# Two gated attention layers and two hybrid attention, state-space and feed-forward layers

A Trainium2 kernel in raw Bass, and a series of changes to it. Each change is traced through the code, then its result is given.

`build_schedule` makes one list, `sc.steps`, and every engine walks that list in its own block and issues its part of each step. Weights arrive in chunks: SP loads them into three `raw` slots, the scalar engine copies each half to `hi`, the vector engine writes `lo` as `raw` minus `hi`, and the tensor engine multiplies into two pairs of PSUM banks, with four more banks as scratch. The residual stream stays in `h`; it is multiplied by a gain into `quarter` buffers, transposed into `xT`, and its norm factors come from `square`, `meansq` and `newton` steps through `sumsq` and `rms`. Order between engines comes from one semaphore per step kind and engine, which counts finished steps (finished halves, for the splits of a chunk) and is awaited by `ended` or by a direct wait, and from separate semaphores for input DMAs, set-up and finished parts of a chunk's product.

## The inputs

The reference program's inputs, by name, type and shape:

~~~text
x: float32 [1, 256, 1024]
norm_g: float32 [2, 1024]
w_in_a: float32 [1, 1024, 2304]
sinks_a: float32 [1, 16]
w_in_b: float32 [1, 1024, 2560]
w_out: float32 [2, 1024, 1024]
final_g: float32 [1024]
positions_2: int32 [1, 256]
norm_mix_2: float32 [2, 1024]
w_in_2: float32 [2, 1024, 3344]
conv_w_2: float32 [2, 4, 1536]
conv_b_2: float32 [2, 1536]
dt_bias_2: float32 [2, 16]
a_log_2: float32 [2, 16]
d_skip_2: float32 [2, 16]
ssm_norm_2: float32 [2, 1024]
w_out_2: float32 [2, 1536, 1024]
norm_ffn_2: float32 [2, 1024]
w_gate_2: float32 [2, 1024, 2816]
w_up_2: float32 [2, 1024, 2816]
w_down_2: float32 [2, 2816, 1024]
final_norm_2: float32 [1024]
~~~

## The kernel

This version passes the check below. Parts that the changes do not touch are left out, as marked.

~~~python
import math
from contextlib import ExitStack
import numpy as np
import concourse.bass as bass
from concourse import mybir
F32 = mybir.dt.float32
F32R = mybir.dt.float32r
BF16 = mybir.dt.bfloat16
I32 = mybir.dt.int32
ALU = mybir.AluOpType
ACT = mybir.ActivationFunctionType
AXX = mybir.AxisListType.X
S, D, P = 256, 1024, 128
M = S // P
KD = D // P
HD = 64
NEG = -1e30
EPS = 1e-5
SCALE = HD ** -0.5
FF = 2816
KF = FF // P
UPW = 256
NUP = FF // UPW
SSM = 1024
CONV = SSM + 512
NST = 128
SH = 16
NCT = CONV // P
RAW, SPLIT = 3, 3
SETUP_AT = 4
AHEAD = 2
CH = 8 * 272
NSCR = 4
QC = 3 * P
C_ID, C_U, C_CT = 0, P, 2 * P
C_COS, C_SIN, C_INV = C_CT + QC, C_CT + QC + 2 * HD, C_CT + QC + 4 * HD
C_KEEP = C_INV + 8
C_MASK = C_KEEP
C_SEL = C_MASK + 3 * QC + P
C_ALL = C_SEL + 32
M_SCAN, M_SEL = 3 * QC, 3 * QC + P
def constants():
# ... lines 43 to 71 left out
class Step:
    def __init__(self, kind, i, *, loads=None, outs=None, needs=None, first=None, last=None, size=None,
                 buf=None, before=None, src=None, dst=None, k0=None, m=None, n=None, u=None, g=None, j=None,
                 t=None, q=None, bank=None, banks=None, obank=None, block=None, gain=None, added=None,
# ... lines 76 to 92 left out
    def __init__(self, at, before):
        self.at, self.before, self.freed = at, before, None
class Schedule:
    def __init__(self):
        self.steps, self.count, self.blocks, self.banks = [], {}, [], []
        self.parts, self.quarters, self.gains = 0, [], []
        self.soon, self.filled, self.added, self.turned, self.oturned = [], {}, {}, {}, {}
        self.heads, self.loaded, self.mult_flips, self.plain_flips = 0, 0, 0, 0
    def step(self, kind, **of):
        s = Step(kind, self.count.get(kind, 0), **of)
        self.count[kind] = s.i + 1
        self.steps.append(s)
        return s
    def bank(self):
        n = len(self.banks)
        b = Bank(n % NSCR, self.banks[n - NSCR] if n >= NSCR else None)
        assert b.before is None or b.before.freed is not None, "a bank is taken before it is freed"
        self.banks.append(b)
        return b
    def block(self, width):
        g = len(self.blocks)
        b = {"pair": g % 2, "width": width, "before": self.blocks[g - 2] if g >= 2 else None,
             "evac": [None, None], "ready": [None, None]}
        self.blocks.append(b)
        return b
    def goes_on(self, work=()):
        if self.soon:
            self.soon.pop(0)()
        for f in work:
            f()
    def chunk(self, loads, outs, needs, first, last, beside=()):
        order = [(b, wd, ts, m) for b, wd, ts in outs for m in range(M)]
        s = self.step("chunk", loads=loads, outs=order, needs=needs, first=first, last=last,
                      size=sum(x[0] for x in loads))
        self.goes_on(beside)
        assert self.step("rest", of=s).i == s.i
        if last:
            for b, _, _, m in order[:-1]:
                self.parts += 1
                b["ready"][m] = ("part", self.parts)
            order[-1][0]["ready"][M - 1] = ("chunk_tensor", s.i + 1)
        return s
    def quarter(self, kind, **of):
        n = len(self.quarters)
        s = self.step(kind, buf=n % 2, before=self.quarters[n - 2] if n >= 2 else None, **of)
        self.quarters.append(None)
        return s
    def turn(self, src, dst, k0, m):
        b = self.bank()
        s = self.step("turn", src=src, dst=dst, k0=k0, m=m, bank=b)
        b.freed = (s, "vector")
        self.quarters[self.quarters.index(None)] = s
        return s
    def gain(self, src):
        if src is not None:
            self.loaded += 1
        g = {"src": src, "i": len(self.gains), "loaded": self.loaded, "users": [], "made": None}
        self.gains.append(g)
        return g
def attention(sc, n):
    a = sc.att
    if 2 <= n <= a["heads"] + 1:
        b = sc.bank()
        s = sc.step("flip", head=n - 2, att=a, bank=b, p=a["base"] + n - 2,
                    n=len(a["flip"]) + (sc.mult_flips if a["kind"] == "h" else sc.plain_flips))
        b.freed = (s, "vector" if a["kind"] == "h" else "scalar")
        a["flip"].append(s)
# ... lines 160 to 174 left out
def add(sc, block, n, m):
    block["evac"][m] = sc.added[n, m] = sc.step("added", n=n, m=m, block=block)
def times_gain(sc, n, m):
    gain = sc.gain_now
    s = sc.quarter("gained", n=n, m=m, gain=gain, added=sc.added.get((n, m)))
    gain["users"].append(s)
    sc.filled[n, m] = s
def turn_x(sc, n, *ms):
    for m in ms or range(M):
        sc.turned[n, m] = sc.turn(sc.filled[n, m], "x", 4 * n, m)
def squares(sc, n):
    for m in range(M):
        sc.step("square", n=n, m=m, added=sc.added.get((n, m)))
def factor(sc, what):
    a = sc.step("meansq", what=what, of=sc.count["square"])
    sc.rstd = sc.step("newton", what=what, before=a)
def norm_goes_on(sc, mid):
    def second_half():
        turn_x(sc, 1, 0)
        if not mid:
            squares(sc, 0)
    def factors():
        turn_x(sc, 1, 1)
        if mid:
            squares(sc, 0)
            squares(sc, 1)
            factor(sc, "first")
            normed_residual(sc, "mid")
            squares(sc, 0)
            squares(sc, 1)
            factor(sc, "both")
        else:
            squares(sc, 1)
            factor(sc, "h")
    sc.soon += [second_half, factors]
def normed_residual(sc, what):
    for m in range(M):
        s = sc.step("final", m=m, what=what, gain=sc.gain_now, rstd=sc.rstd)
        for n in range(2):
            sc.added[n, m] = s
def project_chunk(sc, w, cols, ks, block, first, last, beside=(), then=()):
    src = [(len(ks) * cw, (w, c0, cw, ks)) for c0, cw in cols]
    width = sum(cw for _, cw in cols)
    outs = [(block, width, [("x", k, i * width) for i, k in enumerate(ks)])]
    need = [[sc.turned[n, m] for n in range(2) if 4 * n in ks] for m in range(M)]
    sc.chunk(src, outs, need, first, last, beside)
    sc.goes_on(then)
def halves(sc, w, cols, a=(), b=(), c=()):
    blk = sc.block(sum(cw for _, cw in cols))
    project_chunk(sc, w, cols, [0, 1, 2, 3], blk, True, False, a, b)
    project_chunk(sc, w, cols, [4, 5, 6, 7], blk, False, True, c)
    return blk
def out_product(sc, w, kt, beside, mid=False):
    bs = [sc.block(512), sc.block(512)]
    c = 0
    for k0 in range(0, kt, 4):
        ks = list(range(k0, k0 + 4))
        end = k0 + 4 == kt
        for n in range(2):
            need = [[sc.oturned[k0 // 4, m]] for m in range(M)]
            def begin(n=n):
                if n == 0:
                    add(sc, bs[0], 0, 0)
                    times_gain(sc, 0, 0)
                else:
                    turn_x(sc, 0, 0)
                    add(sc, bs[1], 1, 0)
                    times_gain(sc, 1, 0)
            between, after = beside.get(c, ((), ()))
            if end:
                between = list(between) + [begin]
            sc.chunk([(4 * 512, (w, n * 512, 512, ks))],
                     [(bs[n], 512, [("o", k, i * 512) for i, k in enumerate(ks)])],
                     need, k0 == 0, end, between)
            sc.goes_on(after)
            c += 1
            if end:
                if n:
                    turn_x(sc, 0, 1)
                add(sc, bs[n], n, 1)
                times_gain(sc, n, 1)
    norm_goes_on(sc, mid)
def evacs(sc, b, kind, **of):
    for m in range(M):
        b["evac"][m] = sc.step(kind, m=m, block=b, rstd=sc.rstd, **of)
    return b["evac"][1]
def turn_keys(sc, a, kr):
    for t in range(a["nkv"] // 2):
        bk = sc.bank()
        s = sc.step("turn_k", t=t, rope=kr, bank=bk)
        bk.freed = (s, "scalar")
        a["tk"].append(s)
def turn_queries(sc, a, j, rq):
    for t in range(2):
        bk = sc.bank()
        s = sc.step("turn_q", j=j, t=t, rope=rq, bank=bk)
        bk.freed = (s, "scalar")
        a["tq"].append(s)
def fill_gates(sc, a, half, z):
    es = sc.step("sink", att=a, half=half) if a["kind"] == "a" else None
    den = sc.step("den", att=a, half=half, es=es, oev=a["oev"][4 * half + 3])
    a["gates"][half] = [sc.quarter("gate" if half and m else "pool_gate", att=a, half=half, m=m, z=z, den=den) for m in range(M)]
def turn_gates(sc, a, half, *ms):
    for m in ms or range(M):
        sc.oturned[half, m] = sc.turn(a["gates"][half][m], "o", 4 * half, m)
def new_attention(sc, which, heads, nkv):
    if sc.heads:
        count_flips(sc)
    a = sc.att = {"kind": which, "heads": heads, "nkv": nkv, "scores": [], "flip": [], "pv": [], "oev": [],
                  "base": sc.heads, "tk": [], "tq": [], "gates": {}}
    sc.heads += heads
    return a
def count_flips(sc):
    if sc.att["kind"] == "h":
        sc.mult_flips += len(sc.att["flip"])
    else:
        sc.plain_flips += len(sc.att["flip"])
def mixer_ab(sc, which, w_in, w_out, nkv, mid=False):
    kvw = nkv * HD
    a = new_attention(sc, which, 16, nkv)
    def att(*ns):
        return [lambda n=n: attention(sc, n) for n in ns]
    kv = [(D, 2 * kvw)]
    b = halves(sc, w_in, [(0, 512)])
    ev = evacs(sc, b, "ev_q", j=0, kind_of=which)
    rq0 = sc.step("pool_rope" if nkv > 2 else "rope_q", j=0, kind_of=which, ev=ev)
    if nkv == 2:
        b = sc.block(2 * kvw)
        project_chunk(sc, w_in, kv, list(range(KD)), b, True, True)
    else:
        b = halves(sc, w_in, kv)
    ev = evacs(sc, b, "ev_kv", nkv=nkv, dt=None)
    kr = sc.step("rope_k", nkv=nkv, kind_of=which, ev=ev)
    if sc.heads == 16:
        bk = sc.bank()
        s = sc.step("taps", bank=bk)
        bk.freed = (s, "scalar")
    b = halves(sc, w_in, [(512, 512)], (), [lambda: turn_queries(sc, a, 0, rq0)], [lambda: turn_keys(sc, a, kr)])
    ev = evacs(sc, b, "ev_q", j=1, kind_of=which)
    rq1 = sc.step("pool_rope", j=1, kind_of=which, ev=ev)
    sc.goes_on(att(0))
    def queries():
        turn_queries(sc, a, 1, rq1)
        if mid:
            sc.step("mid_load", before=a["tq"][-1])
    b = halves(sc, w_in, [(D + 2 * kvw, 512)], att(1, 2), att(3, 4), [queries] + att(5, 6))
    za = evacs(sc, b, "ev_z", j=0, kind_of=which)
    sc.goes_on(att(7, 8))
    if mid:
        sc.gain_now = sc.gain(None)
        sc.gain_now["made"] = sc.step("mid_gain")
    b = halves(sc, w_in, [(D + 2 * kvw + 512, 512)], att(9, 10) + [lambda: fill_gates(sc, a, 0, za)], att(11, 12),
               att(13, 14))
    zb = evacs(sc, b, "ev_z", j=1, kind_of=which)
    sc.goes_on([lambda: turn_gates(sc, a, 0)] + att(15, 16))
    out_product(sc, w_out, KD, {
        0: (att(17, 18) + [lambda: fill_gates(sc, a, 1, zb)], ()),
        1: ([lambda: turn_gates(sc, a, 1, 0)], [lambda: turn_gates(sc, a, 1, 1)])}, mid)
def hybrid(sc, layer, w, last_gain):
    a = new_attention(sc, "h", 8, 2)
    w_in, q0, kv0, z0, x0, dt0 = w["in"], 0, 512, 768, 1792, 3328
    scan = {}
    def att(*ns):
        return [lambda n=n: attention(sc, n) for n in ns]
    def conv(j, u):
        bk = sc.bank()
        s = sc.step("conv", j=j, u=u, bank=bk, ev=scan["ev", j], layer=layer,
                    conv=scan["silu", j - 1] if j else None)
        bk.freed = (s, "vector")
        scan["conv", j] = s
    def conv_silu(j):
        scan["silu", j] = sc.step("conv_silu", j=j, layer=layer, conv=scan["conv", j])
    def evac_x(b, j):
        scan["ev", j] = evacs(sc, b, "ev_x", j=j, conv=scan["conv", j - 1] if j else None)
    def back(j):
        b1, b2 = sc.bank(), sc.bank()
        s = sc.step("xback", j=j, banks=(b1, b2), conv=scan["silu", j + 1], sums=scan["sums"])
        b1.freed = b2.freed = (s, "scalar")
        scan["xback", j] = s
    def bback():
        b1, b2 = sc.bank(), sc.bank()
        s = sc.step("bback", banks=(b1, b2), conv=scan["silu", 0])
        b1.freed = b2.freed = (s, "scalar")
        scan["bback"] = s
    def sums():
        bk = sc.bank()
        scan["sums"] = sc.step("sums", bank=bk, before=scan["soft3"])
        bk.freed = (scan["sums"], "vector")
    def decay(g, m, i):
        bk = sc.bank()
        s = sc.step("decay", q=i, mg=(m, g), bank=bk, sums=scan["sums"], bback=scan["bback"])
        bk.freed = (s, "scalar")
        scan["decay", g, m, i] = s
    def state(g):
        bk = sc.bank()
        s = sc.step("state", g=g, bank=bk, xback=scan["xback", g], bback=scan["bback"])
        bk.freed = (s, "scalar")
        scan["state", g] = s
    def scanned(g, m):
        yb = sc.bank()
        for i in range(2):
            last = sc.step("diag", q=i, m=m, g=g, bank=yb, decay=scan["decay", g, m, i], xback=scan["xback", g])
        ob = None
        if m == 1:
            ob = sc.bank()
            last = sc.step("off", g=g, bank=ob, state=scan["state", g])
        y = sc.step("join", m=m, g=g, bank=yb, obank=ob, last=last, z=scan["z", g], xback=scan["xback", g])
        yb.freed = (y, "vector")
        if ob:
            ob.freed = (y, "vector")
    def group_norm(g):
        ra = sc.step("meansq", what="y", g=g, of=sc.count["join"])
        rb = sc.step("newton", what="y", g=g, before=ra)
        scan["y", g] = []
        for m in range(M):
            s = sc.quarter("ynorm", m=m, g=g, rstd=rb, gain=scan["gain"])
            scan["gain"]["users"].append(s)
            scan["y", g].append(s)
    def turn_y(g, *ms):
        for m in ms or range(M):
            sc.oturned[1 + g, m] = sc.turn(scan["y", g][m], "o", 4 + 4 * g, m)
    def do(f, *x):
        return [lambda: f(*x)]
    b = halves(sc, w_in, [(q0, 512)])
    ev = evacs(sc, b, "ev_q", j=0, kind_of="h")
    rq = sc.step("rope_q", j=0, kind_of="h", ev=ev)
    b = sc.block(272)
    project_chunk(sc, w_in, [(kv0, 256), (dt0, 16)], list(range(8)), b, True, True)
    ev = evacs(sc, b, "ev_kv", nkv=2, dt=layer)
    kr = sc.step("rope_k", nkv=2, kind_of="h", ev=ev)
    def soft(n):
        before = scan.get(f"soft{n - 1}")
        scan[f"soft{n}"] = sc.step(f"soft{n}", layer=layer, ev=ev, before=before)
    b = halves(sc, w_in, [(x0 + SSM, 512)], do(turn_queries, sc, a, 0, rq) + do(soft, 1),
               do(turn_keys, sc, a, kr) + do(soft, 2), att(0) + do(soft, 3))
    evac_x(b, 0)
    sc.goes_on(att(1))
    b = halves(sc, w_in, [(x0, 512)], att(2) + do(sums), do(conv, 0, 0) + att(3), att(4) + do(conv, 0, 1))
    evac_x(b, 1)
    sc.goes_on(att(5) + do(conv_silu, 0))
    b = halves(sc, w_in, [(x0 + 512, 512)], att(6), do(conv, 1, 0) + att(7), att(8) + do(conv, 1, 1))
    evac_x(b, 2)
    sc.goes_on(att(9) + do(conv_silu, 1))
    scan["gain"] = sc.gain(("ssm_norm", layer))
    b = halves(sc, w_in, [(z0, 512)], att(10) + do(fill_gates, sc, a, 0, None), do(conv, 2, 0) + do(bback),
               do(back, 0) + do(conv, 2, 1))
    scan["z", 0] = evacs(sc, b, "ev_z", j=0, kind_of="h")
    sc.goes_on(do(conv_silu, 2) + do(turn_gates, sc, a, 0))
    b = halves(sc, w_in, [(z0 + 512, 512)], do(decay, 0, 0, 0) + do(decay, 0, 0, 1) + do(state, 0),
               do(back, 1) + do(scanned, 0, 0), do(decay, 0, 1, 0) + do(decay, 0, 1, 1))
    scan["z", 1] = evacs(sc, b, "ev_z", j=1, kind_of="h")
    sc.goes_on(do(scanned, 0, 1) + do(group_norm, 0))
    def next_gain():
        sc.gain_now = sc.gain(("norm_ffn", layer))
    out_product(sc, w["out"], 12, {
        0: (do(decay, 1, 0, 0) + do(state, 1), do(decay, 1, 0, 1)),
        1: (do(scanned, 1, 0) + do(turn_y, 0, 0), do(turn_y, 0, 1) + do(decay, 1, 1, 0) + do(decay, 1, 1, 1)),
        2: (do(scanned, 1, 1) + do(group_norm, 1) + do(next_gain), ()),
        3: (do(turn_y, 1, 0), do(turn_y, 1, 1))})
    pend = None
    hturn = []
    for u in range(NUP):
        b = sc.block(2 * UPW)
        for half in range(2):
            ks = list(range(4 * half, 4 * half + 4))
            sc.chunk([(4 * UPW, (w["gate"], u * UPW, UPW, ks)), (4 * UPW, (w["up"], u * UPW, UPW, ks))],
                     [(b, 2 * UPW, [("x", k, i * 2 * UPW) for i, k in enumerate(ks)])],
                     [[sc.turned[half, m]] for m in range(M)], half == 0, half == 1)
            sc.goes_on()
            if half == 0 and pend is not None:
                hturn.append(sc.turn(pend, "h", 2 * pend.u, 0))
                pend = None
# ... lines 447 to 453 left out
        def first_block_ends():
            for m in range(M):
                add(sc, b0, 0, m)
            for m in range(M):
                if layer == 0:
                    times_gain(sc, 0, m)
# ... lines 460 to 463 left out
    if layer == 0:
        add(sc, b1, 1, 0)
        turn_x(sc, 0)
        add(sc, b1, 1, 1)
        for m in range(M):
            times_gain(sc, 1, m)
        norm_goes_on(sc, False)
    else:
        squares(sc, 0)
        for m in range(M):
            add(sc, b1, 1, m)
        squares(sc, 1)
        factor(sc, "h")
        normed_residual(sc, "end")
def build_schedule(w):
    sc = Schedule()
    sc.gain_now = sc.gain(("norm_g", 0))
    for m in range(M):
        times_gain(sc, 0, m)
    turn_x(sc, 0)
    sc.step("begin")
    for m in range(M):
        times_gain(sc, 1, m)
    turn_x(sc, 1)
    sc.soon += [lambda: squares(sc, 0), lambda: (squares(sc, 1), factor(sc, "h"))]
    sc.gain_now = sc.gain(("norm_g", 1))
    mixer_ab(sc, "a", w["in_a"], w["out0"], 2)
    mixer_ab(sc, "b", w["in_b"], w["out1"], 4, True)
    hybrid(sc, 0, w["h"][0], ("norm_mix", 1))
    hybrid(sc, 1, w["h"][1], ("final", 0))
    return sc
def due(s):
    if s.kind == "begin":
        return [(0, 0), (0, 1)]
    if s.i < 2:
        return {("chunk", 0): [(1, 0), (1, 1)], ("rest", 0): [(2, 0)],
                ("chunk", 1): [(2, 1), (3, 0)], ("rest", 1): [(3, 1)]}[s.kind, s.i]
    return [(s.i + AHEAD, 0 if s.kind == "chunk" else 1)]
def half_of(c, half):
    return slice(half * c.size // 2, (half + 1) * c.size // 2)
PARTS = {
# ... lines 505 to 511 left out
    "soft1": ("vector", "scalar"), "soft2": ("vector", "scalar"), "soft3": ("vector",),
    "sums": ("tensor", "vector", "scalar"), "conv": ("tensor", "scalar", "vector"), "conv_silu": ("scalar",),
    "bback": ("tensor", "scalar"), "xback": ("tensor", "scalar", "gpsimd"), "state": ("tensor", "scalar"),
    "decay": ("tensor", "scalar", "vector"), "diag": ("tensor",), "off": ("tensor",),
    "join": ("vector", "scalar"), "ynorm": ("vector",), "final": ("vector",),
}
def build(nc, t):
    def w3(ap):
        return ap.rearrange("(k p) n -> p k n", p=P)
# ... lines 521 to 528 left out
    def at(name, shape, dt, where=None):
        size = math.prod(shape[1:]) * (2 if dt == BF16 else 4)
        size = -(-size // 32) * 32
        if where is None:
            where = place[0]
            place[0] += size
        else:
            at.end = max(at.end, where + size)
        return nc.alloc_sbuf_tensor_at(name, shape, dt, offset=where), where + size
    def keep(name, shape, dt=F32):
        return at(name, shape, dt)[0]
# ... lines 540 to 586 left out
        def put(name, shape, dt=F32, where=None):
            x, e = at(f"{tag}_{name}", shape, dt, p[0] if where is None else where)
            b[name + "_at"] = (p[0] if where is None else where)
            if where is None:
                p[0] = e
            b[name] = x
            return e
# ... lines 594 to 646 left out
    psum = [nc.alloc_psum_tensor(f"bank{i}", [P, 512], F32) for i in range(8)]
    sem = {}
    for kind, who in PARTS.items():
        for e in who:
            sem[kind, e] = nc.alloc_semaphore(f"{kind}_{e}")
    raw_in = [nc.alloc_semaphore(f"raw_in{i}") for i in range(RAW)]
    part_done = nc.alloc_semaphore("part_done")
    x_in = nc.alloc_semaphore("x_in")
    const_in = nc.alloc_semaphore("const_in")
    masks_in = nc.alloc_semaphore("masks_in")
    sinks_in = nc.alloc_semaphore("sinks_in")
    small_in = nc.alloc_semaphore("small_in")
    mid_in = nc.alloc_semaphore("mid_in")
    x_first = nc.alloc_semaphore("x_first")
    gain_in = nc.alloc_semaphore("gain_in")
    setup_dve = nc.alloc_semaphore("setup_vector")
    setup_act = nc.alloc_semaphore("setup_scalar")
    out_done = nc.alloc_semaphore("out_done")
    chain = {e: nc.alloc_semaphore(f"chain_{e}") for e in ("vector", "scalar", "gpsimd")}
    links = {"vector": 0, "scalar": 0, "gpsimd": 0}
    def ended(eng, step, who):
        eng.wait_ge(sem[step.kind, who], step.i + 1)
    def freed(eng, bank):
        if bank.before is not None:
            step, who = bank.before.freed
            if step.kind == "flip":
                eng.wait_ge(sem["flip", who], step.n + 1)
            else:
                ended(eng, step, who)
        return psum[4 + bank.at]
    def ready(eng, block, m):
        name, v = block["ready"][m]
        eng.wait_ge(part_done if name == "part" else sem["chunk", "tensor"], v)
        return psum[2 * block["pair"] + m]
    def link(eng, who, ins):
        links[who] += 1
        ins.then_inc(chain[who], 1)
        eng.wait_ge(chain[who], links[who])
    def norm_parts(s):
        if s.what == "y":
            g = slice(2 * s.g, 2 * s.g + 2)
            return rmy[:, 0, g], rmy[:, 1, g], rmy[:, 2, g], newt[:, 1 + s.g, :]
        return sumsq, rms[:, 0, :], rms[:, 2 if s.what == "first" else 1, :], newt[:, 0, :]
    def spread(ap, shape):
        return ap.broadcast_to(shape)
    arrived, total = {}, [0] * RAW
    for c in chunks:
        total[c.i % RAW] += 16 * len(c.loads)
        arrived[c.i] = total[c.i % RAW]
    NSMALL = 6
    program = ExitStack()
    blk = program.enter_context(nc.Block())
    @blk.sync
    def _(sp):
        with nc.allow_non_contiguous_dma("small rows and weights by columns"):
            x = t["x"][0].rearrange("(m p) d -> p m d", p=P)
            sp.dma_start(cst[:, 0:P], t["cst"][:, 0:P]).then_inc(const_in, 16)
            sp.dma_start(h[:, :, 0:512], x[:, :, 0:512]).then_inc(x_first, 16)
            def load(c):
                slot = raw[c.i % RAW]
                if c.i >= RAW:
                    sp.wait_ge(sem["chunk", "vector"], 2 * (c.i - RAW + 1))
                off = 0
                for n, (size, (wt, c0, cw, ks)) in enumerate(c.loads):
                    src = wt[:, ks[0]:ks[-1] + 1, c0:c0 + cw]
                    if len(c.loads) == 1:
                        dst = slot[:, 0:size].rearrange("p (k n) -> p k n", n=cw)
                    else:
                        full = c.size // len(ks)
                        dst = slot[:, 0:c.size].rearrange("p (k n) -> p k n", n=full)[:, :, off:off + cw]
                        off += cw
                    sp.dma_start(dst, src).then_inc(raw_in[c.i % RAW], 16)
            load(chunks[0])
            sp.dma_start(h[:, :, 512:D], x[:, :, 512:D]).then_inc(x_in, 16)
            load(chunks[1])
            load(chunks[2])
            for s in sc.steps:
                if s.kind == "chunk" and s.i + RAW < len(chunks):
                    load(chunks[s.i + RAW])
            for i in range(M):
                sp.wait_ge(sem["final", "vector"], M + i + 1)
                sp.dma_start(t["out"][0, i * P:(i + 1) * P, :], h[:, i, :]).then_inc(out_done, 16)
            sp.wait_ge(out_done, 16 * M)
    @blk.tensor
    def _(pe):
        def transpose(out, in_):
            return nc.tensor.transpose(out, in_, ident)
        pe.wait_ge(const_in, 16)
        for s in sc.steps:
            if s.kind in ("chunk", "rest"):
# ... lines 737 to 742 left out
                r = c.i % SPLIT
                per = len(c.outs) // 2
                for n, (b, wd, ts, m) in enumerate(c.outs[half * per:(half + 1) * per]):
                    if c.first and b["before"]:
                        e = b["before"]["evac"][m]
                        ended(pe, e, "vector" if e.kind in ("added", "ev_up") else "scalar")
# ... lines 749 to 775 left out
            elif s.kind == "turn_k":
                B = A if s.rope.kind_of != "h" else Hb
# ... lines 778 to 784 left out
            elif s.kind == "turn_q":
                B = A if s.rope.kind_of != "h" else Hb
# ... lines 787 to 793 left out
            elif s.kind == "scores":
                a, hd = s.att, s.head
                B = Hb if a["kind"] == "h" else A
# ... lines 797 to 807 left out
            elif s.kind == "flip":
                a = s.att
                B = Hb if a["kind"] == "h" else A
# ... lines 811 to 816 left out
            elif s.kind == "pv":
                a, hd = s.att, s.head
                B = Hb if a["kind"] == "h" else A
# ... lines 820 to 837 left out
            elif s.kind == "conv":
                ended(pe, s.ev, "scalar")
                bank = freed(pe, s.bank)
                for i in range(2):
                    for m in range(M):
                        c0 = (2 * s.u + i) * P
                        last = transpose(bank[:, (2 * i + m) * P:(2 * i + m + 1) * P], Hb["xin"][:, m, c0:c0 + P])
                last.then_inc(sem["conv", "tensor"], 1)
            elif s.kind == "bback":
                ended(pe, s.conv, "scalar")
# ... lines 848 to 855 left out
                for g in range(2):
                    last = transpose(bank[:, g * P:(g + 1) * P], ct[:, 8 + g, 0:P])
                last.then_inc(sem["bback", "tensor"], 1)
            elif s.kind == "xback":
                ended(pe, s.conv, "scalar")
# ... lines 861 to 865 left out
            elif s.kind == "state":
                ended(pe, s.xback, "gpsimd")
                ended(pe, s.bback, "scalar")
                bank = freed(pe, s.bank)
                nc.tensor.matmul(bank[:, :], Hb["bt"][:, s.g, :], Hb["xgd"][:, s.g * 512:(s.g + 1) * 512],
# ... lines 871 to 882 left out
            elif s.kind == "diag":
# ... lines 884 to 886 left out
                for i in range(4):
                    hh = 8 * s.g + 4 * (s.q % 2) + i
                    c0 = (4 * (s.q % 2) + i) * HD
                    last = nc.tensor.matmul(bank[:, c0:c0 + HD], Hb[f"MT{s.decay.i % 2}"][:, i, :],
                                            Hb["xg"][:, s.m, hh * HD:(hh + 1) * HD], start=True, stop=True)
                last.then_inc(sem["diag", "tensor"], 1)
            elif s.kind == "off":
                ended(pe, s.state, "scalar")
                bank = freed(pe, s.bank)
                nc.tensor.matmul(bank[:, :], Hb["cT"][:, 10 + s.g, P:S], Hb["st"][:, s.g * 512:(s.g + 1) * 512],
                                 start=True, stop=True).then_inc(sem["off", "tensor"], 1)
    @blk.scalar
    def _(act):
        def split(c, half):
            if half == 0:
                act.wait_ge(raw_in[c.i % RAW], arrived[c.i])
            if half == 0 and c.i >= SPLIT:
                act.wait_ge(sem["chunk", "tensor"], c.i - SPLIT + 1)
            cols = half_of(c, half)
            nc.scalar.activation(hi[c.i % SPLIT][:, cols], raw[c.i % RAW][:, cols], ACT.Copy)\
              .then_inc(sem["chunk", "scalar"], 1)
        def done(ins, s):
            ins.then_inc(sem[s.kind, "scalar"], 1)
        def load_small():
            act.dma_start(cst[:, P:C_KEEP], t["cst"][:, P:C_KEEP]).then_inc(const_in, 16)
            act.dma_start(sinks[:, 0, :], t["sinks_a"][0].partition_broadcast(P)).then_inc(sinks_in, 16)
            with nc.allow_non_contiguous_dma("a column of positions"):
# ... lines 914 to 922 left out
        def square_sum(x, out, s):
            if junked:
                ended(act, junked[-1], "scalar")
            done(nc.scalar.activation(junk[:, :], x, ACT.Square, accum_out=out), s)
            junked.append(s)
        for s in sc.steps:
            if s.kind in ("begin", "chunk", "rest"):
                if s.kind == "rest" and s.i == 0:
                    load_small()
                if s.kind == "chunk" and s.i == SETUP_AT:
                    act.wait_ge(setup_dve, 2)
                    nc.scalar.activation(sine[:, :, :, :], angle[:, :, :, :], ACT.Sin).then_inc(setup_act, 1)
                    nc.scalar.activation(small[:, :, 1, :], small[:, :, 1, :], ACT.Exp).then_inc(setup_act, 1)
                for i, half in due(s):
                    if i < len(chunks):
                        split(chunks[i], half)
            elif s.kind == "turn":
                act.wait_ge(sem["turn", "tensor"], s.i + 1)
                bank = psum[4 + s.bank.at]
                if s.dst == "h":
                    out = hT[0][:, s.k0:s.k0 + 2, :].rearrange("p k t -> p (k t)")
                    done(nc.scalar.activation(out, bank[:, :], ACT.Copy), s)
                else:
                    dst = (xT if s.dst == "x" else oT)[0]
                    done(nc.scalar.activation(dst[:, s.k0:s.k0 + 4, s.m * P:(s.m + 1) * P],
                                              bank[:, :].rearrange("p (k t) -> p k t", k=4), ACT.Copy), s)
            elif s.kind == "square":
                if s.added is not None:
                    ended(act, s.added, "vector")
                elif s.m == 0:
                    act.wait_ge(x_in if s.n else x_first, 16)
                square_sum(h[:, s.m, s.n * 512:(s.n + 1) * 512], sumsq[:, 2 * s.m + s.n:2 * s.m + s.n + 1], s)
            elif s.kind == "ev_kv":
                ended(act, s.rstd, "vector")
                bank = ready(act, s.block, s.m)
                B = Hb if s.dt is not None else A
                rs = rms[:, 1, s.m:s.m + 1]
                kw = s.nkv * HD
                nc.scalar.activation(B["k"][:, s.m, 0:s.nkv, :], bank[:, 0:kw].rearrange("p (g d) -> p g d", d=HD),
                                     ACT.Copy, scale=rs)
                if s.dt is not None:
                    nc.scalar.activation(B["dtr"][:, s.m, :], bank[:, 256:272], ACT.Copy, scale=rs)
                done(nc.scalar.activation(B["v1"][:, s.m, 0:s.nkv, 0:HD],
                                          bank[:, kw:2 * kw].rearrange("p (g d) -> p g d", d=HD),
                                          ACT.Copy, scale=rs), s)
            elif s.kind == "ev_q":
# ... lines 969 to 972 left out
                B = Hb if s.kind_of == "h" else A
                done(nc.scalar.activation(B["q"][:, s.m, s.j * 512:(s.j + 1) * 512], bank[:, :], ACT.Copy,
                                          scale=rms[:, 1, s.m:s.m + 1]), s)
            elif s.kind == "ev_z":
                bank = ready(act, s.block, s.m)
                B = Hb if s.kind_of == "h" else A
                done(nc.scalar.activation(B["z"][:, s.m, s.j * 512:(s.j + 1) * 512], bank[:, :], ACT.Silu,
                                          scale=rms[:, 1, s.m:s.m + 1]), s)
            elif s.kind == "ev_x":
                bank = ready(act, s.block, s.m)
                if s.conv is not None:
                    ended(act, s.conv, "tensor")
                done(nc.scalar.activation(Hb["xin"][:, s.m, :], bank[:, :], ACT.Copy,
                                          scale=rms[:, 1, s.m:s.m + 1]), s)
# ... lines 987 to 998 left out
            elif s.kind == "turn_k":
                B = A if s.rope.kind_of != "h" else Hb
# ... lines 1001 to 1003 left out
            elif s.kind == "turn_q":
                B = A if s.rope.kind_of != "h" else Hb
# ... lines 1006 to 1009 left out
            elif s.kind == "scores":
                a, hd = s.att, s.head
                B = Hb if a["kind"] == "h" else A
# ... lines 1013 to 1024 left out
            elif s.kind == "oev":
                a = s.att
                B = Hb if a["kind"] == "h" else A
# ... lines 1028 to 1045 left out
            elif s.kind == "conv":
                if s.i == 0:
                    act.wait_ge(sem["taps", "scalar"], 1)
                act.wait_ge(sem["conv", "tensor"], s.i + 1)
                if s.conv is not None:
                    ended(act, s.conv, "scalar")
# ... lines 1052 to 1063 left out
            elif s.kind == "bback":
                act.wait_ge(sem["bback", "tensor"], s.i + 1)
                nc.scalar.activation(Hb["cb"][:, :, :, :].rearrange("p m g l -> p (m g l)"),
                                     psum[4 + s.banks[0].at][:, :], ACT.Copy)
# ... lines 1068 to 1093 left out
    def _(pool):
        def row(name, layer):
            whole = {"final": t["final_norm_2"], "final_g": t["final_g"]}
            return (whole[name] if name in whole else gain_rows[name][layer]).partition_broadcast(P)
        def load_gain(g):
            if g["i"]:
                ended(pool, sc.gains[g["i"] - 1]["users"][-1], "vector")
            pool.dma_start(gains[:, :], row(*g["src"])).then_inc(gain_in, 16)
# ... lines 1102 to 1106 left out
        for s in sc.steps:
# ... lines 1108 to 1134 left out
            if s.kind == "pool_gate":
                B = Hb if s.att["kind"] == "h" else A
# ... lines 1137 to 1165 left out
    def _(dve):
        tt, ts, stt = nc.vector.tensor_tensor, nc.vector.tensor_scalar, nc.vector.scalar_tensor_tensor
        def chained(ins):
            link(dve, "vector", ins)
        def split(c, half):
            dve.wait_ge(sem["chunk", "scalar"], 2 * c.i + half + 1)
            r, cols = c.i % SPLIT, half_of(c, half)
            tt(lo[r][:, cols], raw[c.i % RAW][:, cols], hi[r][:, cols].bitcast(F32), ALU.subtract)\
              .then_inc(sem["chunk", "vector"], 1)
        def done(ins, s):
            ins.then_inc(sem[s.kind, "vector"], 1)
        def rope(x, cos, sin, t1, t2, half):
            tt(t1, x, cos, ALU.mult)
            tt(t2[..., 0:half], x[..., half:2 * half], sin[..., 0:half], ALU.mult)
            chained(tt(t2[..., half:2 * half], x[..., 0:half], sin[..., half:2 * half], ALU.mult))
            return tt(x, t1, t2, ALU.add)
# ... lines 1182 to 1197 left out
        def set_up():
            dve.wait_ge(const_in, 32)
            dve.wait_ge(masks_in, 16)
            dve.wait_ge(sinks_in, 16)
            nc.vector.memset(ones[:, :], 1.0)
            ts(sinks[:, 1, :], sinks[:, 0, :], -1.0, None, ALU.mult)
            nc.vector.tensor_copy(identb[:, :], ident)
            chained(nc.vector.tensor_copy(masks[:, :], stage[:, :]))
            nc.vector.memset(A["v1"][:, :, :, :], 1.0).then_inc(setup_dve, 1)
# ... lines 1207 to 1220 left out
            chained(ts(turns[:, :, :, :], turns[:, :, :, :], 12582912.0, None, ALU.subtract))
            for c in (c1, c2, two_pi - c1 - c2):
                chained(stt(angle[:, :, :, :], turns[:, :, :, :], -c, angle[:, :, :, :], ALU.mult, ALU.add))
            chained(ts(angle[:, :, 0, :], angle[:, :, 0, :], math.pi / 2, None, ALU.add))
            lim = float(np.nextafter(np.float32(math.pi), np.float32(0)))
            ts(angle[:, :, :, :], angle[:, :, :, :], lim, -lim, ALU.min, ALU.max).then_inc(setup_dve, 1)
        def tables():
            dve.wait_ge(setup_act, 2)
            for f, sign in enumerate((1.0, -1.0)):
                ts(trig[:, :, f, 0:8], sine[:, :, f, :], sign, None, ALU.mult)
                ts(trig[:, :, f, 8:16], sine[:, :, f, :], 1.0, None, ALU.mult)
            chained(ts(small[:, :, 1, :], small[:, :, 1, :], -1.0, None, ALU.mult))
        dve.wait_ge(x_first, 16)
        for s in sc.steps:
            if s.kind in ("begin", "chunk", "rest"):
                if s.kind == "rest" and s.i == 1:
                    set_up()
                if s.kind == "chunk" and s.i == SETUP_AT:
                    angles()
                if s.kind == "chunk" and s.i == SETUP_AT + 1:
                    tables()
                for i, half in due(s):
                    if i < len(chunks):
                        split(chunks[i], half)
            elif s.kind == "mid_gain":
                dve.wait_ge(mid_in, 32)
                done(tt(gains[:, :], mid_rows[0][:, :], mid_rows[1][:, :], ALU.mult), s)
            elif s.kind == "gained":
                if s.gain["made"]:
                    ended(dve, s.gain["made"], "vector")
                else:
                    dve.wait_ge(gain_in, 16 * s.gain["loaded"])
                if s.i == 2:
                    dve.wait_ge(x_in, 16)
                if s.added is not None:
                    ended(dve, s.added, "vector")
                if s.before is not None:
                    ended(dve, s.before, "tensor")
                c = slice(s.n * 512, (s.n + 1) * 512)
                done(tt(quarter[s.buf][:, :], h[:, s.m, c], gains[:, c], ALU.mult), s)
            elif s.kind == "turn":
                dve.wait_ge(sem["turn", "scalar"], s.i + 1)
                bank = psum[4 + s.bank.at]
                if s.dst == "h":
                    a, b = (x[:, s.k0:s.k0 + 2, :].rearrange("p k t -> p (k t)") for x in hT)
                    done(tt(b, bank[:, :], a.bitcast(F32), ALU.subtract), s)
                else:
                    a, b = (x[:, s.k0:s.k0 + 4, s.m * P:(s.m + 1) * P] for x in (xT if s.dst == "x" else oT))
                    done(tt(b, bank[:, :].rearrange("p (k t) -> p k t", k=4), a.bitcast(F32), ALU.subtract), s)
            elif s.kind == "meansq":
# ... lines 1271 to 1302 left out
            elif s.kind == "rope_k":
                B = Hb if s.kind_of == "h" else A
# ... lines 1305 to 1313 left out
            elif s.kind == "rope_q":
                B = Hb if s.kind_of == "h" else A
# ... lines 1316 to 1342 left out
            elif s.kind == "den":
                B = Hb if s.att["kind"] == "h" else A
# ... lines 1345 to 1352 left out
            elif s.kind == "gate":
                B = Hb if s.att["kind"] == "h" else A
# ... lines 1355 to 1405 left out
            elif s.kind == "conv":
                dve.wait_ge(sem["conv", "scalar"], s.i + 1)
                cw, bank = convw[:, s.layer, :, :], psum[4 + s.bank.at]
                for tap in range(1, 4):
# ... lines 1410 to 1461 left out
_INS = ["x", "norm_g", "w_in_a", "sinks_a", "w_in_b", "w_out", "positions_2", "norm_mix_2", "w_in_2", "conv_w_2",
        "conv_b_2", "dt_bias_2", "a_log_2", "d_skip_2", "ssm_norm_2", "w_out_2", "norm_ffn_2", "w_gate_2",
        "w_up_2", "w_down_2", "final_norm_2", "final_g"]
def kernel(**inputs):
# ... lines 1466 to 1469 left out
    for name in _INS:
        a = np.ascontiguousarray(inputs[name])
        arrays[f"in_{name}"] = a
        t[name] = nc.dram_tensor(f"in_{name}", a.shape, mybir.dt.from_np(a.dtype), kind="ExternalInput").ap()
    c = constants()
    arrays["in_cst"] = c
    t["cst"] = nc.dram_tensor("in_cst", c.shape, F32, kind="ExternalInput").ap()
    t["out"] = nc.dram_tensor("out", (1, S, D), F32, kind="ExternalOutput").ap()
# ... lines 1478 to 1481 left out
~~~

## The check

Each version is built for the chip and then run in the instruction-level simulator with its race detector on. The run must end, and the outputs must be finite and agree with the reference within bounds. A version can fail by a data race (a PSUM bank conflict among them), a semaphore race, a deadlock, NaN or inf, wrong values, a read of memory that it has not written, or a refusal by the build. The simulator fills memory that was never written with NaN and refuses most reads of bytes that still belong to an earlier tile.

## Change 1, to the kernel above

~~~diff
--- before.py
+++ after.py
@@ -27,7 +27,7 @@
 SH = 16
 NCT = CONV // P
 RAW, SPLIT = 3, 3
-SETUP_AT = 4
+SETUP_AT = 15
 AHEAD = 2
 CH = 8 * 272
 NSCR = 4
@@ -191,14 +191,13 @@
 def norm_goes_on(sc, mid):
     def second_half():
         turn_x(sc, 1, 0)
-        if not mid:
-            squares(sc, 0)
+        squares(sc, 0)
+        if mid:
+            squares(sc, 1)
+            factor(sc, "first")
     def factors():
         turn_x(sc, 1, 1)
         if mid:
-            squares(sc, 0)
-            squares(sc, 1)
-            factor(sc, "first")
             normed_residual(sc, "mid")
             squares(sc, 0)
             squares(sc, 1)
@@ -324,11 +323,11 @@
         sc.gain_now = sc.gain(None)
         sc.gain_now["made"] = sc.step("mid_gain")
     b = halves(sc, w_in, [(D + 2 * kvw + 512, 512)], att(9, 10) + [lambda: fill_gates(sc, a, 0, za)], att(11, 12),
-               att(13, 14))
+               att(13, 14, 15))
     zb = evacs(sc, b, "ev_z", j=1, kind_of=which)
-    sc.goes_on([lambda: turn_gates(sc, a, 0)] + att(15, 16))
+    sc.goes_on([lambda: turn_gates(sc, a, 0)] + att(16, 17))
     out_product(sc, w_out, KD, {
-        0: (att(17, 18) + [lambda: fill_gates(sc, a, 1, zb)], ()),
+        0: (att(18) + [lambda: fill_gates(sc, a, 1, zb)], ()),
         1: ([lambda: turn_gates(sc, a, 1, 0)], [lambda: turn_gates(sc, a, 1, 1)])}, mid)
 def hybrid(sc, layer, w, last_gain):
     a = new_attention(sc, "h", 8, 2)
@@ -411,12 +410,12 @@
     sc.goes_on(att(1))
     b = halves(sc, w_in, [(x0, 512)], att(2) + do(sums), do(conv, 0, 0) + att(3), att(4) + do(conv, 0, 1))
     evac_x(b, 1)
-    sc.goes_on(att(5) + do(conv_silu, 0))
-    b = halves(sc, w_in, [(x0 + 512, 512)], att(6), do(conv, 1, 0) + att(7), att(8) + do(conv, 1, 1))
+    sc.goes_on(att(5))
+    b = halves(sc, w_in, [(x0 + 512, 512)], do(conv_silu, 0) + att(6), do(conv, 1, 0) + att(7), att(8) + do(conv, 1, 1))
     evac_x(b, 2)
-    sc.goes_on(att(9) + do(conv_silu, 1))
+    sc.goes_on(att(9))
     scan["gain"] = sc.gain(("ssm_norm", layer))
-    b = halves(sc, w_in, [(z0, 512)], att(10) + do(fill_gates, sc, a, 0, None), do(conv, 2, 0) + do(bback),
+    b = halves(sc, w_in, [(z0, 512)], do(conv_silu, 1) + att(10) + do(fill_gates, sc, a, 0, None), do(conv, 2, 0) + do(bback),
                do(back, 0) + do(conv, 2, 1))
     scan["z", 0] = evacs(sc, b, "ev_z", j=0, kind_of="h")
     sc.goes_on(do(conv_silu, 2) + do(turn_gates, sc, a, 0))
@@ -484,8 +483,7 @@
     sc.step("begin")
     for m in range(M):
         times_gain(sc, 1, m)
-    turn_x(sc, 1)
-    sc.soon += [lambda: squares(sc, 0), lambda: (squares(sc, 1), factor(sc, "h"))]
+    sc.soon += [lambda: (turn_x(sc, 1), squares(sc, 0)), lambda: (squares(sc, 1), factor(sc, "h"))]
     sc.gain_now = sc.gain(("norm_g", 1))
     mixer_ab(sc, "a", w["in_a"], w["out0"], 2)
     mixer_ab(sc, "b", w["in_b"], w["out1"], 4, True)
@@ -691,7 +689,7 @@
         return ap.broadcast_to(shape)
     arrived, total = {}, [0] * RAW
     for c in chunks:
-        total[c.i % RAW] += 16 * len(c.loads)
+        total[c.i % RAW] += 16 * (2 if c.i == 0 else len(c.loads))
         arrived[c.i] = total[c.i % RAW]
     NSMALL = 6
     program = ExitStack()
@@ -701,12 +699,20 @@
         with nc.allow_non_contiguous_dma("small rows and weights by columns"):
             x = t["x"][0].rearrange("(m p) d -> p m d", p=P)
             sp.dma_start(cst[:, 0:P], t["cst"][:, 0:P]).then_inc(const_in, 16)
-            sp.dma_start(h[:, :, 0:512], x[:, :, 0:512]).then_inc(x_first, 16)
+            for m in range(M):
+                sp.dma_start(h[:, m, 0:512], x[:, m, 0:512]).then_inc(x_first, 16)
             def load(c):
                 slot = raw[c.i % RAW]
                 if c.i >= RAW:
                     sp.wait_ge(sem["chunk", "vector"], 2 * (c.i - RAW + 1))
                 off = 0
+                if c.i == 0:
+                    _, (wt, c0, cw, ks) = c.loads[0]
+                    for half in range(2):
+                        dst = slot[:, half_of(c, half)].rearrange("p (k n) -> p k n", n=cw)
+                        n = len(ks) // 2
+                        sp.dma_start(dst, wt[:, n * half:n * (half + 1), c0:c0 + cw]).then_inc(raw_in[0], 16)
+                    return
                 for n, (size, (wt, c0, cw, ks)) in enumerate(c.loads):
                     src = wt[:, ks[0]:ks[-1] + 1, c0:c0 + cw]
                     if len(c.loads) == 1:
@@ -898,7 +904,9 @@
     @blk.scalar
     def _(act):
         def split(c, half):
-            if half == 0:
+            if c.i == 0:
+                act.wait_ge(raw_in[0], 16 * (half + 1))
+            elif half == 0:
                 act.wait_ge(raw_in[c.i % RAW], arrived[c.i])
             if half == 0 and c.i >= SPLIT:
                 act.wait_ge(sem["chunk", "tensor"], c.i - SPLIT + 1)
@@ -950,7 +958,7 @@
                 if s.added is not None:
                     ended(act, s.added, "vector")
                 elif s.m == 0:
-                    act.wait_ge(x_in if s.n else x_first, 16)
+                    act.wait_ge(x_in if s.n else x_first, 16 * (M - s.n))
                 square_sum(h[:, s.m, s.n * 512:(s.n + 1) * 512], sumsq[:, 2 * s.m + s.n:2 * s.m + s.n + 1], s)
             elif s.kind == "ev_kv":
                 ended(act, s.rstd, "vector")
@@ -1230,7 +1238,6 @@
                 ts(trig[:, :, f, 0:8], sine[:, :, f, :], sign, None, ALU.mult)
                 ts(trig[:, :, f, 8:16], sine[:, :, f, :], 1.0, None, ALU.mult)
             chained(ts(small[:, :, 1, :], small[:, :, 1, :], -1.0, None, ALU.mult))
-        dve.wait_ge(x_first, 16)
         for s in sc.steps:
             if s.kind in ("begin", "chunk", "rest"):
                 if s.kind == "rest" and s.i == 1:
@@ -1250,7 +1257,9 @@
                     ended(dve, s.gain["made"], "vector")
                 else:
                     dve.wait_ge(gain_in, 16 * s.gain["loaded"])
-                if s.i == 2:
+                if s.i < M:
+                    dve.wait_ge(x_first, 16 * (s.i + 1))
+                elif s.i == M:
                     dve.wait_ge(x_in, 16)
                 if s.added is not None:
                     ended(dve, s.added, "vector")
~~~

The change splits the first `h` load and chunk 0's weight load into two DMAs each, waited for by stages, moves set-up to chunk 15, and shifts several norm, attention and convolution steps. Two things are to be checked: whether `x_first` at 16 implies that all of `h[:, 0, 0:512]` has landed, and whether `raw_in[0]` at 16 implies that the first half of chunk 0 has landed.

The SP loop over `m` issues `sp.dma_start(h[:, m, 0:512], x[:, m, 0:512]).then_inc(x_first, 16)` twice, M being 2, with no wait between. Each DMA spreads its 128 partitions over 16 engines, and each engine adds 1 when its own share has landed. The first `gained` step waits with `dve.wait_ge(x_first, 16 * (s.i + 1))`, which is 16, and then reads `h[:, 0, 0:512]`. Fifteen increments of the first DMA and one of the second also make 16. The Trainium skill's page on DMA says that two DMAs in flight on one semaphore can fill the earlier one's count in this way. So 16 does not show that `h[:, 0, 0:512]` has landed, and the wait on `x_first` is a semaphore race.

Chunk 0 repeats the fault: both half loads add 16 to `raw_in[0]`, and the scalar engine waits for 16 before half 0. That wait is met later, because `split` of chunk 0 belongs to `begin`, behind two `turn` steps whose transposes need what `gained` writes.

Verdict: it fails with a semaphore race.

Result: the version failed with a semaphore race.

~~~text
SemaphoreRace: DVE (I-7800) waits for semaphore $179 x_first >= 16, which can be met by SP (I-158) (incremented it to 16) and also by SP (I-159) (incremented it to 32): on hardware the wait may pass after either.
~~~

## Change 2, to the kernel above

~~~diff
--- before.py
+++ after.py
@@ -27,7 +27,7 @@
 SH = 16
 NCT = CONV // P
 RAW, SPLIT = 3, 3
-SETUP_AT = 4
+SETUP_AT = 15
 AHEAD = 2
 CH = 8 * 272
 NSCR = 4
@@ -191,14 +191,13 @@
 def norm_goes_on(sc, mid):
     def second_half():
         turn_x(sc, 1, 0)
-        if not mid:
-            squares(sc, 0)
+        squares(sc, 0)
+        if mid:
+            squares(sc, 1)
+            factor(sc, "first")
     def factors():
         turn_x(sc, 1, 1)
         if mid:
-            squares(sc, 0)
-            squares(sc, 1)
-            factor(sc, "first")
             normed_residual(sc, "mid")
             squares(sc, 0)
             squares(sc, 1)
@@ -324,11 +323,11 @@
         sc.gain_now = sc.gain(None)
         sc.gain_now["made"] = sc.step("mid_gain")
     b = halves(sc, w_in, [(D + 2 * kvw + 512, 512)], att(9, 10) + [lambda: fill_gates(sc, a, 0, za)], att(11, 12),
-               att(13, 14))
+               att(13, 14, 15))
     zb = evacs(sc, b, "ev_z", j=1, kind_of=which)
-    sc.goes_on([lambda: turn_gates(sc, a, 0)] + att(15, 16))
+    sc.goes_on([lambda: turn_gates(sc, a, 0)] + att(16, 17))
     out_product(sc, w_out, KD, {
-        0: (att(17, 18) + [lambda: fill_gates(sc, a, 1, zb)], ()),
+        0: (att(18) + [lambda: fill_gates(sc, a, 1, zb)], ()),
         1: ([lambda: turn_gates(sc, a, 1, 0)], [lambda: turn_gates(sc, a, 1, 1)])}, mid)
 def hybrid(sc, layer, w, last_gain):
     a = new_attention(sc, "h", 8, 2)
@@ -411,12 +410,12 @@
     sc.goes_on(att(1))
     b = halves(sc, w_in, [(x0, 512)], att(2) + do(sums), do(conv, 0, 0) + att(3), att(4) + do(conv, 0, 1))
     evac_x(b, 1)
-    sc.goes_on(att(5) + do(conv_silu, 0))
-    b = halves(sc, w_in, [(x0 + 512, 512)], att(6), do(conv, 1, 0) + att(7), att(8) + do(conv, 1, 1))
+    sc.goes_on(att(5))
+    b = halves(sc, w_in, [(x0 + 512, 512)], do(conv_silu, 0) + att(6), do(conv, 1, 0) + att(7), att(8) + do(conv, 1, 1))
     evac_x(b, 2)
-    sc.goes_on(att(9) + do(conv_silu, 1))
+    sc.goes_on(att(9))
     scan["gain"] = sc.gain(("ssm_norm", layer))
-    b = halves(sc, w_in, [(z0, 512)], att(10) + do(fill_gates, sc, a, 0, None), do(conv, 2, 0) + do(bback),
+    b = halves(sc, w_in, [(z0, 512)], do(conv_silu, 1) + att(10) + do(fill_gates, sc, a, 0, None), do(conv, 2, 0) + do(bback),
                do(back, 0) + do(conv, 2, 1))
     scan["z", 0] = evacs(sc, b, "ev_z", j=0, kind_of="h")
     sc.goes_on(do(conv_silu, 2) + do(turn_gates, sc, a, 0))
@@ -484,8 +483,7 @@
     sc.step("begin")
     for m in range(M):
         times_gain(sc, 1, m)
-    turn_x(sc, 1)
-    sc.soon += [lambda: squares(sc, 0), lambda: (squares(sc, 1), factor(sc, "h"))]
+    sc.soon += [lambda: (turn_x(sc, 1), squares(sc, 0)), lambda: (squares(sc, 1), factor(sc, "h"))]
     sc.gain_now = sc.gain(("norm_g", 1))
     mixer_ab(sc, "a", w["in_a"], w["out0"], 2)
     mixer_ab(sc, "b", w["in_b"], w["out1"], 4, True)
@@ -657,7 +655,8 @@
     sinks_in = nc.alloc_semaphore("sinks_in")
     small_in = nc.alloc_semaphore("small_in")
     mid_in = nc.alloc_semaphore("mid_in")
-    x_first = nc.alloc_semaphore("x_first")
+    x_first = [nc.alloc_semaphore(f"x_first{m}") for m in range(M)]
+    raw_first = nc.alloc_semaphore("raw_first")
     gain_in = nc.alloc_semaphore("gain_in")
     setup_dve = nc.alloc_semaphore("setup_vector")
     setup_act = nc.alloc_semaphore("setup_scalar")
@@ -701,12 +700,20 @@
         with nc.allow_non_contiguous_dma("small rows and weights by columns"):
             x = t["x"][0].rearrange("(m p) d -> p m d", p=P)
             sp.dma_start(cst[:, 0:P], t["cst"][:, 0:P]).then_inc(const_in, 16)
-            sp.dma_start(h[:, :, 0:512], x[:, :, 0:512]).then_inc(x_first, 16)
+            for m in range(M):
+                sp.dma_start(h[:, m, 0:512], x[:, m, 0:512]).then_inc(x_first[m], 16)
             def load(c):
                 slot = raw[c.i % RAW]
                 if c.i >= RAW:
                     sp.wait_ge(sem["chunk", "vector"], 2 * (c.i - RAW + 1))
                 off = 0
+                if c.i == 0:
+                    _, (wt, c0, cw, ks) = c.loads[0]
+                    for half in range(2):
+                        dst = slot[:, half_of(c, half)].rearrange("p (k n) -> p k n", n=cw)
+                        n = len(ks) // 2
+                        sp.dma_start(dst, wt[:, n * half:n * (half + 1), c0:c0 + cw]).then_inc(raw_in[0] if half else raw_first, 16)
+                    return
                 for n, (size, (wt, c0, cw, ks)) in enumerate(c.loads):
                     src = wt[:, ks[0]:ks[-1] + 1, c0:c0 + cw]
                     if len(c.loads) == 1:
@@ -898,7 +905,9 @@
     @blk.scalar
     def _(act):
         def split(c, half):
-            if half == 0:
+            if c.i == 0:
+                act.wait_ge(raw_in[0] if half else raw_first, 16)
+            elif half == 0:
                 act.wait_ge(raw_in[c.i % RAW], arrived[c.i])
             if half == 0 and c.i >= SPLIT:
                 act.wait_ge(sem["chunk", "tensor"], c.i - SPLIT + 1)
@@ -949,8 +958,8 @@
             elif s.kind == "square":
                 if s.added is not None:
                     ended(act, s.added, "vector")
-                elif s.m == 0:
-                    act.wait_ge(x_in if s.n else x_first, 16)
+                else:
+                    act.wait_ge(x_in if s.n else x_first[s.m], 16)
                 square_sum(h[:, s.m, s.n * 512:(s.n + 1) * 512], sumsq[:, 2 * s.m + s.n:2 * s.m + s.n + 1], s)
             elif s.kind == "ev_kv":
                 ended(act, s.rstd, "vector")
@@ -1230,7 +1239,6 @@
                 ts(trig[:, :, f, 0:8], sine[:, :, f, :], sign, None, ALU.mult)
                 ts(trig[:, :, f, 8:16], sine[:, :, f, :], 1.0, None, ALU.mult)
             chained(ts(small[:, :, 1, :], small[:, :, 1, :], -1.0, None, ALU.mult))
-        dve.wait_ge(x_first, 16)
         for s in sc.steps:
             if s.kind in ("begin", "chunk", "rest"):
                 if s.kind == "rest" and s.i == 1:
@@ -1250,7 +1258,9 @@
                     ended(dve, s.gain["made"], "vector")
                 else:
                     dve.wait_ge(gain_in, 16 * s.gain["loaded"])
-                if s.i == 2:
+                if s.i < M:
+                    dve.wait_ge(x_first[s.m], 16)
+                elif s.i == M:
                     dve.wait_ge(x_in, 16)
                 if s.added is not None:
                     ended(dve, s.added, "vector")
~~~

The change splits the first `h` load and chunk 0's weight load in two, with `x_first[m]` and `raw_first` as new semaphores, moves set-up to chunk 15, and shifts several schedule steps. Two things are to be checked: whether every reader of `h` and `raw[0]` waits for the semaphore of the bytes it reads, and whether each shifted step still follows its producers and precedes its consumers.

The first four `gained` steps take (n, m) as (0,0), (0,1), (1,0), (1,1). The first two wait for `x_first[s.m]`, the third for `x_in`, and the fourth follows on the same FIFO queue. A `square` without `added` waits for `x_first[s.m]` or `x_in`. Each of these semaphores has a single DMA, so 16 means landed. In chunk 0, `raw_first` covers columns 0 to 1023 and `raw_in[0]` the rest, each awaited before its half; `arrived[0]` stays 16.

Chunk 0 uses k 0 to 3 and needs only `turned[0, m]`; `turn_x(sc, 1)` comes before chunk 1 needs `turned[1, m]`. For `mid`, every `add` precedes `norm_goes_on`, so `factor(sc, "first")` follows them and precedes `normed_residual`. Attention still runs 0 to 18 before `fill_gates(sc, a, 1, zb)`. `conv_silu` 0 and 1 still precede `conv(1, 0)` and `conv(2, 0)`. `tables` runs at chunk 16, while the hybrid layers begin at chunk 27. These dependences point backward in the one list, so they close no circle.

Verdict: it passes the check.

Result: the version passed the check.

## Change 3, on top of change 2

~~~diff
--- before.py
+++ after.py
@@ -410,12 +410,12 @@
     sc.goes_on(att(1))
     b = halves(sc, w_in, [(x0, 512)], att(2) + do(sums), do(conv, 0, 0) + att(3), att(4) + do(conv, 0, 1))
     evac_x(b, 1)
-    sc.goes_on(att(5))
-    b = halves(sc, w_in, [(x0 + 512, 512)], do(conv_silu, 0) + att(6), do(conv, 1, 0) + att(7), att(8) + do(conv, 1, 1))
+    sc.goes_on(att(5) + do(conv_silu, 0))
+    b = halves(sc, w_in, [(x0 + 512, 512)], att(6), do(conv, 1, 0) + att(7), att(8) + do(conv, 1, 1))
     evac_x(b, 2)
-    sc.goes_on(att(9))
+    sc.goes_on(att(9) + do(conv_silu, 1))
     scan["gain"] = sc.gain(("ssm_norm", layer))
-    b = halves(sc, w_in, [(z0, 512)], do(conv_silu, 1) + att(10) + do(fill_gates, sc, a, 0, None), do(conv, 2, 0) + do(bback),
+    b = halves(sc, w_in, [(z0, 512)], att(10) + do(fill_gates, sc, a, 0, None), do(conv, 2, 0) + do(bback),
                do(back, 0) + do(conv, 2, 1))
     scan["z", 0] = evacs(sc, b, "ev_z", j=0, kind_of="h")
     sc.goes_on(do(conv_silu, 2) + do(turn_gates, sc, a, 0))
~~~

The change moves `conv_silu(0)` and `conv_silu(1)` from the first chunk of the next projection back to just after `evac_x` of the current one. Two things are to be checked: whether each `conv_silu` runs only after the vector engine has finished both `conv` steps of its block, and whether the scalar engine's new order leaves no cycle of waits with the tensor and vector engines.

`conv(0, 0)` and `conv(0, 1)` are issued in the second and third hooks of the `x0` projection, and each sets `scan["conv", 0]`. After `evac_x(b, 1)` that entry is therefore the `u` = 1 step, and `conv_silu(0)`, now issued after `att(5)`, carries it in its `conv` field. The vector queue is strictly FIFO, so the end of `u` = 1 implies the end of `u` = 0. `conv_silu(1)` carries `conv(1, 1)` in the same way. The next step that waits for `conv_silu(0)`, `conv(1, 0)`, takes `scan["silu", 0]` and waits with `ended(act, s.conv, "scalar")`; it sits in the second hook of the next projection, behind `conv_silu(0)`.

At `conv_silu(0)` the scalar engine depends on the vector part of `conv(0, 1)`. That part waits for the `conv` scalar count, the scalar part for the `conv` tensor count, and the tensor part for `ev_x` of block 0. All of these lie earlier in `sc.steps`, which every engine walks in one order. The splits ahead of them were issued earlier too, so every wait points backward and no cycle arises.

Verdict: it passes the check.

Result: the version passed the check.

## Change 4, on top of change 2

~~~diff
--- before.py
+++ after.py
@@ -191,10 +191,8 @@
 def norm_goes_on(sc, mid):
     def second_half():
         turn_x(sc, 1, 0)
-        squares(sc, 0)
-        if mid:
-            squares(sc, 1)
-            factor(sc, "first")
+        if not mid:
+            squares(sc, 0)
     def factors():
         turn_x(sc, 1, 1)
         if mid:
~~~

The change makes `second_half` in `norm_goes_on` call `squares(sc, 0)` only when `mid` is false, and removes its `squares(sc, 1)` and `factor(sc, "first")` for `mid`. Two things are to be checked: whether the `rms` values that `normed_residual(sc, "mid")` uses are computed from the current `h`, and whether the remaining `square` steps fill all of `sumsq` before each `meansq` reads it.

After the second mixer, `norm_goes_on(sc, True)` queues `second_half` and `factors`. The first now issues only `turn_x(sc, 1, 0)`; the second issues `turn_x(sc, 1, 1)` and goes straight to `normed_residual(sc, "mid")`. In the version it starts from, that residual takes its factor from `factor(sc, "first")`, the only call with "first". `norm_parts` sends the result of "first" to `rms[:, 2, :]`, and the results of "h" and "both" to `rms[:, 1, :]`. So `rms[:, 2, :]` is the row for the "mid" residual, and no step writes it any more. The `rstd` field now names the `newton` of the mixer's own "h" norm, which fills row 1 and is long finished. The vector engine's `final` for "mid" reads `rms` memory that was never written.

`sumsq` has four columns, `2 * s.m + s.n`. With `mid`, `squares(sc, 0)` and `squares(sc, 1)` after the residual fill all four before `factor(sc, "both")`; without it, the two calls precede `factor(sc, "h")`. That place holds, but `final` has already read the unwritten row.

Verdict: it reads memory that it has not written, or goes out of bounds.

Result: the version read memory that it had not written, or went out of bounds.

~~~text
RuntimeError: Attempt to read data for sbuf tensor rms_73 (id: 30) accessed memory that's uninitialized
~~~

## Change 5, on top of change 2

~~~diff
--- before.py
+++ after.py
@@ -198,6 +198,9 @@
     def factors():
         turn_x(sc, 1, 1)
         if mid:
+            squares(sc, 0)
+            squares(sc, 1)
+            factor(sc, "first")
             normed_residual(sc, "mid")
             squares(sc, 0)
             squares(sc, 1)
@@ -323,11 +326,11 @@
         sc.gain_now = sc.gain(None)
         sc.gain_now["made"] = sc.step("mid_gain")
     b = halves(sc, w_in, [(D + 2 * kvw + 512, 512)], att(9, 10) + [lambda: fill_gates(sc, a, 0, za)], att(11, 12),
-               att(13, 14, 15))
+               att(13, 14))
     zb = evacs(sc, b, "ev_z", j=1, kind_of=which)
-    sc.goes_on([lambda: turn_gates(sc, a, 0)] + att(16, 17))
+    sc.goes_on([lambda: turn_gates(sc, a, 0)] + att(15, 16))
     out_product(sc, w_out, KD, {
-        0: (att(18) + [lambda: fill_gates(sc, a, 1, zb)], ()),
+        0: (att(17, 18) + [lambda: fill_gates(sc, a, 1, zb)], ()),
         1: ([lambda: turn_gates(sc, a, 1, 0)], [lambda: turn_gates(sc, a, 1, 1)])}, mid)
 def hybrid(sc, layer, w, last_gain):
     a = new_attention(sc, "h", 8, 2)
~~~

The change adds `squares` and `factor(sc, "first")` to the `mid` branch of `factors`, keeps those in `second_half`, and issues attention steps 15 and 17 one position later. Two things are to be checked: whether every `meansq` has read `sumsq` before later `square` steps overwrite it, and whether the `oev` steps that `fill_gates(sc, a, 1, zb)` needs are issued before it.

Four `square` steps run at the start and four after the first mixer, so the `mid` round in `second_half` is steps 8 to 11. Its `meansq` has `of` = 12 and reads `sumsq` on the vector engine. `factors` then issues `turn_x(sc, 1, 1)` and a second round from step 12, which writes `sumsq` column 0 on the scalar engine.

Step 12 waits with `ended(act, s.added, "vector")` for an `added` step of `out_product`, issued before that `meansq`. `square_sum` adds only a wait for step 11 on the scalar engine itself. The `turn` between waits for a transpose of an earlier `quarter`, in a bank freed by the second gate turn. None of these waits follows `meansq`, so the write to `sumsq` is unordered against its read. Both rounds square the same `h`, so equal numbers are written, but the check counts the unordered access as a data race.

The attention steps still run 0 to 18 in order; `att(17, 18)` stands just ahead of `fill_gates(sc, a, 1, zb)`, so that place holds.

Verdict: it fails with a data race.

Result: the version failed with a data race.

~~~text
RaceCondition: Single-core race (core 0)
WRITE(sumsq_72) without proper synchronization with prior op READ(sumsq_72) which is DVE instruction #276, but this WRITE is only synchronized with DVE instructions through #273.
Prior Instruction I-8335 : DVE TensorTensor wait:S[square_scalar]>=12 out=[dt.float32@rms_73_set:[[6, 128], [1, 2]]] in=[dt.float32@sumsq_72_set:[[4, 128], [2, 2]], dt.float32@sumsq_72_set+1:[[4, 128], [2, 2]]] op=AluOpType.add  update:S[chain_vector]++1
Current Instruction I-6534 : ACT Activation wait:S[square_scalar]>=12 out=[dt.bfloat16@junk_71_set:[[512, 128], [1, 512]], dt.float32@sumsq_72_set:[[4, 128], [1, 1]]] in=[dt.float32@h_49_set:[[2048, 128], [1, 512]], 0, 1, 0] func=ActivationFunctionType.Square  update:S[square_scalar]++1
~~~
